# A change to a kernel

A Trainium2 kernel in Tile. Each change is traced through the code before it is run; then its result is given, and at the end why.

## The inputs

From the reference program:

~~~python
D_MODEL = 1024
BATCH = 1
SEQ = 2048
DEPTH = 1
CHUNK = 64
A_HEADS = 4
A_HEAD_DIM = 64
A_WIDTH = A_HEADS * A_HEAD_DIM
SGU_BLOCK = 128
B_WIDTH = 256
CONV_WIDTH = 31
C_HEADS = 8
C_HEAD_DIM = 64
C_WIDTH = C_HEADS * C_HEAD_DIM
DECAY_LORA = 64
ICLR_LORA = 64
MIX_WIDTH = A_WIDTH + B_WIDTH + C_WIDTH
PLE_DIM = 256
C_SHIFT_COLS = 3 * C_WIDTH + DECAY_LORA + ICLR_LORA
IN_COLS = 3 * A_WIDTH + 3 * B_WIDTH + C_SHIFT_COLS + C_WIDTH
RMS_EPS = 1e-6
LN_EPS = 1e-5
GN_EPS = 64e-5
DECAY_SCALE = math.exp(-0.5)
kernel_name = "hybrid_sgu_conformer_rwkv7_stream"
_drawn_inputs = setup_inputs
def setup_inputs(seed: int = 0) -> dict:
    key = jax.random.key(seed)
    ks = jax.random.split(key, 40)
    f32 = jnp.float32
    def nrm(k, shape, scale):
        return jax.random.normal(k, shape, f32) * scale
    def gain(k, shape):
        return 1.0 + 0.05 * jax.random.normal(k, shape, f32)
    L = DEPTH
    return {
        'x': nrm(ks[0], (BATCH, SEQ, D_MODEL), 1.0),
        'p': nrm(ks[1], (DEPTH, BATCH, SEQ, PLE_DIM), 1.0),
        'pre_norm_g': gain(ks[2], (L, D_MODEL)),
        'w_in': nrm(ks[3], (L, D_MODEL, IN_COLS), D_MODEL ** -0.5),
        'sgu_ln_g': gain(ks[4], (L, A_WIDTH)),
        'sgu_ln_b': nrm(ks[5], (L, A_WIDTH), 0.01),
        'sgu_w': nrm(ks[6], (L, A_HEADS, SGU_BLOCK, SGU_BLOCK), SGU_BLOCK ** -0.5),
        'sgu_b': 1.0 + nrm(ks[7], (L, A_HEADS, SGU_BLOCK), 0.1),
        'conv_w': nrm(ks[8], (L, CONV_WIDTH, B_WIDTH), CONV_WIDTH ** -0.5),
        'conv_b': nrm(ks[9], (L, B_WIDTH), 0.01),
        'conv_ln_g': gain(ks[10], (L, B_WIDTH)),
        'conv_ln_b': nrm(ks[11], (L, B_WIDTH), 0.01),
        'pw_w': nrm(ks[12], (L, B_WIDTH, B_WIDTH), B_WIDTH ** -0.5),
        'pw_b': nrm(ks[13], (L, B_WIDTH), 0.01),
        'shift_mu': jax.random.uniform(ks[14], (L, C_SHIFT_COLS), f32),
        'w0': nrm(ks[15], (L, C_WIDTH), 0.5),
        'w_up': nrm(ks[16], (L, DECAY_LORA, C_WIDTH), 0.5 * DECAY_LORA ** -0.5),
        'a0': nrm(ks[17], (L, C_WIDTH), 0.5),
        'a_up': nrm(ks[18], (L, ICLR_LORA, C_WIDTH), 0.5 * ICLR_LORA ** -0.5),
        'k_k': 0.85 + nrm(ks[19], (L, C_WIDTH), 0.05),
        'k_a': gain(ks[20], (L, C_WIDTH)),
        'r_k': nrm(ks[21], (L, C_HEADS, C_HEAD_DIM), 0.1),
        'lnx_g': gain(ks[22], (L, C_WIDTH)),
        'lnx_b': nrm(ks[23], (L, C_WIDTH), 0.01),
        'w_out': nrm(ks[24], (L, MIX_WIDTH, D_MODEL), MIX_WIDTH ** -0.5),
        'post_norm_g': gain(ks[25], (L, D_MODEL)),
        'ple_w': nrm(ks[26], (L, PLE_DIM, D_MODEL), PLE_DIM ** -0.5),
        'ple_gate_w': nrm(ks[27], (L, D_MODEL, D_MODEL), D_MODEL ** -0.5),
        'ple_gate_b': nrm(ks[28], (L, D_MODEL), 0.01),
    }
def setup_inputs(seed=0):
    import zlib
    import numpy as np
    out = dict(_drawn_inputs(seed))
    spreads = {}
    factors = {'sgu_ln_g': 4.287,
     'sgu_ln_b': 46.773,
     'conv_b': 8.0,
     'conv_ln_g': 4.609,
     'conv_ln_b': 59.558,
     'pw_b': 40.9,
     'k_k': 64.0,
     'lnx_b': 30.131,
     'ple_gate_b': 43.271,
     'sgu_b': 4.385,
     'w_up': 4.712,
     'k_a': 5.031,
     'lnx_g': 6.005}
    for name, (base, spread) in spreads.items():
        noise = np.random.default_rng([zlib.crc32(name.encode()), seed]).standard_normal(out[name].shape)
        drawn = base * np.exp(spread * noise) if base else spread * noise
        out[name] = __import__('jax').numpy.asarray(drawn.astype(out[name].dtype))
    for name, factor in factors.items():
        out[name] = (out[name] * factor).astype(out[name].dtype)
    return out
~~~

## The kernel

This version passes the check below. Parts that the changes do not touch are left out, as marked.

~~~python
import heapq
import math
from collections import defaultdict, deque
from contextlib import ExitStack
import concourse.bass as bass
import concourse.tile as tile
from concourse import mybir
from concourse.masks import make_identity
from concourse._compat import with_exitstack
F32 = mybir.dt.float32
F32R = mybir.dt.float32r
AF = mybir.ActivationFunctionType
ALU = mybir.AluOpType
AX = mybir.AxisListType
T = 2048
D = 1024
HT = 1024
DECAY = math.exp(-0.5)
RMS_EPS = 1e-6
LN_EPS = 1e-5
GN_EPS = 64e-5
V_PRE, V_MU, V_W0, V_A0, V_KK, V_KA, V_RK, V_LG, V_LB = 0, 8, 21, 25, 29, 33, 37, 41, 45
V_CB, V_CG, V_CBB, V_PB, V_SG, V_CW = 49, 51, 53, 55, 57, 59
V_N = 59 + 62
BUFS = {"L": 12, "mk": 8, "inv": 6, "w": 6, "jk": 1, "pg": 1, "ri": 1, "yc": 2, "yn": 1, "h": 2}
@with_exitstack
def hybrid_kernel(ctx, tc, x, x_t, w_in, vecs, wup, pw_w, sgu_wt, sgu_lnb, sgu_b,
                  w_out, post_g, p_t, ple_w, gate_w, gate_b, out):
    nc = tc.nc
    sb = ctx.enter_context(tc.tile_pool(name="sb", bufs=1))
    psp = ctx.enter_context(tc.tile_pool(name="ps", bufs=1, space=bass.MemoryType.PSUM))
    dr = ctx.enter_context(tc.tile_pool(name="dr", bufs=1, space=bass.MemoryType.DRAM))
    ab_s = dr.tile([4, 128, T], F32, name="ab_s")
    ar_s = dr.tile([32, 128, 4, 128], F32, name="ar_s")
    bk_s = dr.tile([32, 128, 4, 2, 64], F32, name="bk_s")
    v_s = dr.tile([T, 2, 4, 64], F32, name="v_s")
    bo_s = dr.tile([4, 128, T], F32, name="bo_s")
    sg_s = dr.tile([4, 128, T], F32, name="sg_s")
    mx_s = dr.tile([T, D], F32, name="mx_s")
    wo_s = dr.tile([8, 128, 2, 1024], F32, name="wo_s")
    w_s = dr.tile([29, 128, 2, 1024], F32, name="w_s")
    uid = [0]
    def nm(s):
        uid[0] += 1
        return f"{s}{uid[0]}"
    def new(tag, shape=(128, 1024), dt=F32):
        return sb.tile(list(shape), dt, tag=tag, bufs=BUFS[tag], name=nm(tag))
    def at(v):
        tc.cur_priority = int(v * 1000)
    def run(streams):
        heap = []
        for i, g in enumerate(streams):
            heapq.heappush(heap, (next(g), i, g))
        while heap:
            t, i, g = heapq.heappop(heap)
            at(t)
            try:
                heapq.heappush(heap, (next(g), i, g))
            except StopIteration:
                pass
    def zps():
        return psp.tile([128, 1024], F32, tag="z", bufs=2, name=nm("z"))
    def mps(shape=(128, 512), tag="m"):
        return psp.tile(list(shape), F32, tag=tag, bufs=2, name=nm(tag))
    epsr = sb.tile([128, 3], F32, name="epsr")
# ... lines 66 to 68 left out
    warm = sb.tile([128, 1], F32, name="warm")
    nc.scalar.activation(warm, epsr[:, 0:1], AF.Sqrt)
    ident = sb.tile([128, 128], F32, name="ident")
    make_identity(nc, ident)
    ones64 = sb.tile([128, 128], F32R, name="ones64")
    onesm = sb.tile([128, 128], F32R, name="onesm")
    mask = sb.tile([128, 128], F32, name="mask")
# ... lines 76 to 79 left out
    cen = sb.tile([128, 128], F32, name="cen")
# ... lines 81 to 93 left out
    unit = sb.tile([128, 62], F32, name="unit")
# ... lines 95 to 107 left out
    vc = sb.tile([128, V_N], F32, name="vc")
    nc.scalar.copy(vc, vps)
    om = sb.tile([128, 17], F32, name="om")
# ... lines 111 to 114 left out
    def col(i):
        return vc[:, i:i + 1]
# ... lines 117 to 121 left out
    def s_const():
# ... lines 123 to 131 left out
        for j in range(2):
            hi = slice(64 * j, 64 * j + 64)
            for lo in (0, 64):
                nc.scalar.copy(wup_h[lo:lo + 64, j], wup_t[hi])
            nc.gpsimd.tensor_tensor(out=wup_l[hi], in0=wup_t[hi], in1=wup_h[hi, j], op=ALU.subtract)
        nc.sync.dma_start(out=pw_t, in_=pw_w.rearrange("(k p) n -> p k n", p=128))
        yield 1.5
# ... lines 139 to 146 left out
    zl = sb.tile([128, 13], F32, name="zl")
    halo = sb.tile([128, 2, 30], F32, name="halo")
    nc.gpsimd.memset(halo, 0.0)
    pc = sb.tile([128, 32, 4], F32, name="pc")
    def rstd(dst, src, scale, eps_col, n):
        nc.scalar.activation(dst, src, AF.Sqrt, scale=scale, bias=epsr[:, eps_col:eps_col + 1])
        nc.vector.reciprocal(dst, dst)
    def norm_h(g):
        xt = []
        if g == 0:
            for i in range(4):
# ... lines 158 to 162 left out
                rs = sb.tile([128, 2], F32, tag="rs1", bufs=2, name=nm("rs"))
# ... lines 164 to 169 left out
        ssq = sb.tile([128, 4], F32, tag="ssq", bufs=2, name=nm("ssq"))
# ... lines 171 to 174 left out
        rs = sb.tile([128, 4], F32, tag="rs", bufs=2, name=nm("rs"))
# ... lines 176 to 183 left out
        for k2 in range(4):
# ... lines 185 to 188 left out
            xt += [xk[:, 0], xk[:, 1]]
        X[g] = (xt, rb[:, 1], nc.vector if g % 2 == 0 else nc.gpsimd)
    def parts(src, eng):
        hl = [new("mk", dt=F32R) for _ in range(2)]
        nc.scalar.copy(hl[0], src)
        eng.tensor_tensor(out=hl[1], in0=src, in1=hl[0], op=ALU.subtract)
        return hl
    def sums(ps, ones, hls, sl):
        n = 0
        for hl in hls:
            for t in hl:
                nc.tensor.matmul(ps, lhsT=ones, rhs=t[:, sl], start=(n == 0), stop=(n == 2 * len(hls) - 1))
                n += 1
    def recip(t):
        for g in range(4):
            nc.vector.reciprocal(t[:, g * 256:(g + 1) * 256], t[:, g * 256:(g + 1) * 256])
    def build_h(xr, t):
        h = new("h", (128, 2, 8, 512), F32R)
        if len(xr) == 4:
            for i, xi in enumerate(xr):
                sl = slice(i * 128, (i + 1) * 128)
                for b in range(2):
# ... lines 211 to 218 left out
                    nc.scalar.copy(h[:, 0, k4, sl], xb)
                    nc.vector.tensor_tensor(out=h[:, 1, k4, sl], in0=xb, in1=h[:, 0, k4, sl], op=ALU.subtract)
            return h
        xt, rb, eng = xr
        for k in range(8):
# ... lines 224 to 226 left out
            nc.vector.scalar_tensor_tensor(out=h[:, 1, k, :], in0=xt[k], scalar=col(V_PRE + k),
                                           in1=h[:, 0, k, :], op0=ALU.mult, op1=ALU.subtract)
        return h
    def load_w(*cts, tag="w"):
# ... lines 231 to 234 left out
        for wr, ct in zip(wrs, cts):
            ws = [new("w", dt=F32R) for _ in range(2)]
            nc.scalar.copy(ws[0], wr)
            nc.gpsimd.tensor_tensor(out=ws[1], in0=wr, in1=ws[0], op=ALU.subtract)
            for j in range(2):
                nc.sync.dma_start(out=w_s[ct, :, j], in_=ws[j].bitcast(F32))
            r.append(ws)
        return r if len(cts) > 1 else r[0]
    def again(ct):
        ws = [new("w", dt=F32R) for _ in range(2)]
        for j in range(2):
            nc.sync.dma_start(out=ws[j].bitcast(F32), in_=w_s[ct, :, j])
        return ws
    def gemm1(z, ws, h, g):
        n = 0
        for k in range(8):
            for a, b in ((0, 0), (0, 1), (1, 0)):
                nc.tensor.matmul(z[:, g * 512:(g + 1) * 512], lhsT=ws[a][:, k * 128:(k + 1) * 128],
                                 rhs=h[:, b, k, :], start=(n == 0), stop=(n == 23))
                n += 1
                yield 0.216
    def gemm(z, ws, h, g):
        for _ in gemm1(z, ws, h, g):
            pass
    def gemm_t(z, ws, h, first):
        def product(i, a, b, k, start, stop):
            nc.tensor.matmul(z[:, i * 256:(i + 1) * 256], lhsT=h[:, b, k, i * 128:(i + 1) * 128],
                             rhs=ws[k // 4][a][:, (k % 4) * 256:(k % 4 + 1) * 256], start=start, stop=stop)
        if first:
            for i in range(4):
                for n, (a, b) in enumerate(((0, 0), (0, 1), (1, 0))):
                    for k in range(8):
                        product(i, a, b, k, n == 0 and k == 0, n == 2 and k == 7)
            return
        for j in range(2):
            for k in range(8):
                for n, (i, a, b) in enumerate((i, a, b) for a, b in ((0, 0), (0, 1), (1, 0)) for i in (j, j + 2)):
                    product(i, a, b, k, k == 0 and n < 2, k == 7 and n > 3)
    def shift(j, half, z, tag="L"):
        o = new(tag)
        nc.scalar.activation(o, z, AF.Identity, scale=om[:, j:j + 1])
        nc.vector.scalar_tensor_tensor(out=o[:, 1:], in0=z[:, :HT - 1], scalar=col(V_MU + j), in1=o[:, 1:],
                                       op0=ALU.mult, op1=ALU.add)
        if half == 1:
            nc.vector.scalar_tensor_tensor(out=o[:, 0:1], in0=zl[:, j:j + 1], scalar=col(V_MU + j),
                                           in1=o[:, 0:1], op0=ALU.mult, op1=ALU.add)
        else:
            nc.scalar.copy(zl[:, j:j + 1], z[:, HT - 1:HT])
        return o
    def ch(t):
        return t.rearrange("p (c s) -> p c s", s=64)
    def split(dst_hi, dst_lo, src):
        nc.scalar.copy(dst_hi, src)
        nc.vector.tensor_tensor(out=dst_lo, in0=src, in1=dst_hi, op=ALU.subtract)
    ORDER = [2, 8, 3, 6, 24, 9, 7, 12, 16, 13, 20, 17, 21, 4, 14, 0, 18, 22, 15, 19, 5, 23, 1, 10, 11, 25, 26, 27, 28]
    NG = len(ORDER)
    NT = 6
    LORD = [2, 3] + [ct for ct in ORDER if ct not in (2, 3)]
    TG = {ct: i for i, ct in enumerate(ORDER)}
    W, Z, H, X = {}, {}, {}, {}
    XO = ((-1, -0.94, -0.92, -0.88, -0.86), (-0.84, -0.83, -0.82, -0.81, -0.8))
    def s_weights():
        for half in range(2):
            for n, ct in enumerate(LORD):
                if half == 0 and n < 3:
                    yield -0.95
                    if n == 0:
                        W[0, 2], W[0, 3] = load_w(2, 3, tag="inv")
                    elif n == 2:
                        yield -0.93
                        W[0, ct] = load_w(ct, tag="inv")
                elif half == 0:
                    yield n - 2.5
                    W[0, ct] = load_w(ct, tag="inv" if n == 2 else "w")
                elif n < NG - NT + 2:
                    yield NG + n - 2.5
                    W[1, ct] = again(ct)
    def s_wout():
        for k in range(8):
            yield NG + 14.3 + k
            wr = new("w")
            nc.sync.dma_start(out=wr, in_=w_out[k * 128:(k + 1) * 128, :])
            ws = [new("w", dt=F32R) for _ in range(2)]
            split(ws[0], ws[1], wr)
            for j in range(2):
                nc.sync.dma_start(out=wo_s[k, :, j], in_=ws[j].bitcast(F32))
    def s_x():
        for half in range(2):
            b0 = half * (NG - 3.5)
            for g in range(2):
                ng = norm_h(2 * half + g)
                for t in XO[g]:
                    yield b0 + t
                    next(ng, None)
    def s_gemm():
        for half in range(2):
            b0 = half * NG
            yield b0 - 0.79
            H[2 * half] = build_h(X[2 * half], b0 - 1)
            H[2 * half + 1] = build_h(X[2 * half + 1], b0 - 0.4)
            n = 0
            while n < (NG if half == 0 else NG - NT):
                two = half == 0 and n == NG - 2
                yield b0 + n
                cts = ORDER[n:n + 2] if two else ORDER[n:n + 1]
                for ct in cts:
                    Z[half, ct] = zps()
                if cts[0] in (2, 3):
                    gemm_t(Z[half, cts[0]], [W[half, 2], W[half, 3]], H[2 * half + cts[0] - 2],
                           half == 0 and cts[0] == 2)
                    n += 1
                    continue
                for g in range(2):
                    at(b0 + n + (g if two else 0))
                    for ct in cts:
                        gemm(Z[half, ct], W[half, ct], H[2 * half + g], g)
                n += len(cts)
    def s_lora(half, st):
        b0 = half * NG
        yield b0 + TG[24] + 0.1
        zz = Z[half, 24]
# ... lines 356 to 359 left out
        for j, tag in enumerate(("pg", "mk")):
            wa = new(tag, dt=F32R)
            hi, lo = slice(64 * j, 64 * j + 64), slice(64 - 64 * j, 128 - 64 * j)
            nc.scalar.copy(wa[hi], o[hi])
            nc.gpsimd.tensor_tensor(out=wa[lo], in0=o[hi], in1=wa[hi], op=ALU.subtract)
            st["wa"].append(wa)
    def s_conv(half, ct, st):
        b0 = half * NG
        yield b0 + TG[8 + ct] + 0.1
        at(b0 + TG[8 + ct] - 5)
# ... lines 370 to 386 left out
    def s_prep(half, p, st):
        b0 = half * NG
        t0 = half * HT
        yield b0 + TG[12 + p] - 0.6
# ... lines 391 to 424 left out
        for g in range(2):
            sp = mps()
            sums(sp, ones64, [hl], slice(g * 512, (g + 1) * 512))
            nc.vector.tensor_scalar(out=rn[:, g * 512:(g + 1) * 512], in0=sp, scalar1=1e-12, scalar2=None,
                                    op0=ALU.max)
        nc.scalar.activation(rn, rn, AF.Sqrt)
        recip(rn)
# ... lines 432 to 478 left out
    def silu_c(half, p):
        sg = new("pg")
        nc.scalar.activation(sg, Z[half, 25 + p], AF.Silu)
        nc.sync.dma_start(out=sg_s[p, :, half * HT:half * HT + HT], in_=sg)
    def s_silu(half):
        for p in range(4):
            b = half * NG + TG[25 + p]
            yield b + 0.1
            at(b - 5)
            silu_c(half, p)
    def s_sgu(half, st):
        b0 = half * NG
        t0 = half * HT
        vn = [new("mk", (128, 4, 256)) for _ in range(2)]
        mv = sb.tile([128, 8, 2], F32, tag="mv", bufs=2, name=nm("mv"))
        for g in range(2):
# ... lines 495 to 497 left out
            rs2 = sb.tile([128, 4], F32, tag="rs2", bufs=2, name=nm("rs2"))
            for i in range(4):
                bst = sb.tile([128, 6], F32, tag="st", bufs=4, name=nm("st"))
# ... lines 501 to 503 left out
            for i in range(4):
                nc.vector.tensor_scalar(out=vn[g][:, i, :], in0=zv[:, i, :], scalar1=mv[:, 4 * g + i, 0:1],
                                        scalar2=rs2[:, i:i + 1], op0=ALU.subtract, op1=ALU.mult)
        for ct in range(2):
            yield b0 + TG[4 + ct] + 0.1
# ... lines 509 to 530 left out
    def s_pw(half, st):
        b0 = half * NG
        t0 = half * HT
        yield b0 + NG - 8.5
        cv = [st["cv", ct] for ct in range(2)]
        hls = [parts(c, nc.vector) for c in cv]
        for g in range(2):
# ... lines 538 to 540 left out
            for ct in range(2):
                nc.vector.tensor_tensor(out=cv[ct][:, sl], in0=cv[ct][:, sl], in1=mp, op=ALU.subtract)
        yield b0 + NG - 7.6
        hls = []
        for ct in range(2):
# ... lines 546 to 549 left out
        for g in range(2):
# ... lines 551 to 553 left out
            nc.scalar.activation(rb[:, sl], vp, AF.Sqrt, bias=epsr[:, 1:2])
        yield b0 + NG - 7.0
        recip(rb)
        for ct in range(2):
            nc.vector.tensor_tensor(out=cv[ct], in0=cv[ct], in1=rb, op=ALU.mult)
            nc.scalar.activation(cv[ct], cv[ct], AF.Silu, scale=col(V_CG + ct), bias=col(V_CBB + ct))
        if half == 0:
            for ct in range(2):
# ... lines 562 to 564 left out
                for _ in pw_out(half, ct, st):
                    pass
    def pw_in(half, ct, st):
        st["gb", ct] = gb = new("pg")
        nc.scalar.activation(gb, Z[half, 10 + ct], AF.Silu)
    def pw_out(half, ct, st):
        gb = st["gb", ct]
        for g in range(2):
            sl = slice(g * 512, (g + 1) * 512)
            pp = mps(tag="c" if half == 0 else "m")
            for k in range(2):
                nc.tensor.matmul(pp, lhsT=pw_t[:, k, ct * 128:(ct + 1) * 128], rhs=st["cv", k][:, sl],
                                 start=(k == 0), stop=(k == 1))
            yield 1.72
            nc.vector.scalar_tensor_tensor(out=gb[:, sl], in0=pp, scalar=col(V_PB + ct), in1=gb[:, sl],
                                           op0=ALU.add, op1=ALU.mult)
        nc.sync.dma_start(out=ab_s[2 + ct, :, half * HT:half * HT + HT], in_=gb)
    S = []
    S += [s_weights(), s_wout(), s_x(), s_gemm(), s_silu(0), s_const()]
    for half in range(2):
        st = {}
        S += [s_lora(half, st), s_conv(half, 0, st), s_conv(half, 1, st)]
        S += [s_prep(half, p, st) for p in range(4)]
        S += [s_sgu(half, st), s_pw(half, st)]
    run(S)
    P2 = 2 * NG - NT
    wo = []
    def load_wo(b):
        wo.append(new("h", (128, 2, 4, 1024), F32R))
        for k in range(4):
            nc.sync.dma_start(out=wo[-1][:, :, k, :].bitcast(F32), in_=wo_s[4 * b + k])
    def tail():
        cts = ORDER[NG - NT:]
        for n, ct in enumerate(cts[:-2]):
            z = Z[1, ct] = zps()
            for g in range(2):
                yield from gemm1(z, W[1, ct], H[2 + g], g)
            if ct < 12:
                pw_in(1, ct - 10, st)
                yield from pw_out(1, ct - 10, st)
            else:
                silu_c(1, ct - 25)
            if n + 2 < NT:
                W[1, cts[n + 2]] = again(cts[n + 2])
        for ct in cts[-2:]:
            Z[1, ct] = zps()
        for g in range(2):
            for ct in cts[-2:]:
                yield from gemm1(Z[1, ct], W[1, ct], H[2 + g], g)
                if g == 1:
                    silu_c(1, ct - 25)
            load_wo(g)
        pg.append(new("pg"))
        nc.sync.dma_start(out=pg[0], in_=post_g.partition_broadcast(128))
    fq = deque()
    now = [0]
    forced = defaultdict(list)
    dq = deque()
    spent = [0.0]
    DB = 3.3
    def use(t):
        spent[0] += t
    def dve(t):
        while dq and t > 0:
            try:
                c = next(dq[0])
                t -= c
                use(c)
            except StopIteration:
                dq.popleft()
    def mix(gens, budget=0.0):
        done = owed = 0.0
        for g in gens:
            for c in g:
                owed += MIX * c
                if owed > 0.4:
                    for c in pad(owed):
                        done += c
                        owed -= c
        for _ in pad(budget - done):
            pass
    def fill(budget):
        at(P2 + 0.4 * now[0])
        spent[0] = 0.0
        dve(0.5)
        mix([g for k in sorted(forced) if k <= now[0] for g in forced.pop(k)], budget)
        dve(DB - spent[0])
        now[0] += 1
    def pad(t):
        f = now[0]
        while fq and t > 0 and fq[0][0] <= f:
            try:
                c = next(fq[0][1])
                t -= c
                yield c
            except StopIteration:
                fq.popleft()
    def wait(t):
        yield from pad(t)
    def hot():
        at(P2 + 0.4 * now[0] - 8)
    def load_chunk(u, s, i):
        if i == 0:
            u.update({"mk": [], "ar2": new("L", (128, 2, 4, 128)), "bk2": new("L", (128, 2, 4, 128))})
            u["ar"] = [u["ar2"][:, j] for j in range(2)]
            u["bk"] = [u["bk2"][:, j] for j in range(2)]
        c = 2 * s + i
        nc.sync.dma_start(out=u["ar"][i], in_=ar_s[c])
        nc.sync.dma_start(out=u["bk"][i], in_=bk_s[c].rearrange("p q k s -> p q (k s)"))
    def load_v(u, s):
        c = 2 * s
        uv2 = new("L", (128, 2, 2, 256))
        for par in range(2):
            lo = 64 * par
            if c == 0:
                nc.gpsimd.memset(uv2[lo:lo + 64, 0, par, :], 0.0)
            lo = 64 - lo
            for k in range(2):
                nc.sync.dma_start(out=uv2[lo:lo + 64, k, par, :],
                                  in_=v_s[(c + k) * 64:(c + k + 1) * 64, par].rearrange("t q d -> t (q d)"))
        u["uv"] = [uv2[:, 0], uv2[:, 1]]
    def scores(u, s, i, tag="m"):
        if i == 0:
            if s % 2 == 0:
                B[s // 2] = {"g": new("inv", (128, 2, 16, 32)), "mk": [], "ar": []}
            u["b"] = B[s // 2]
        g = u["b"]
        ci = 2 * (s % 2) + i
        ar, bk = u["ar"][i], u["bk"][i]
        mk = new("mk", (128, 2, 4, 128))
        u["mk"].append(mk)
        g["mk"].append(mk)
        g["ar"].append(ar)
        sp = [mps((128, 4, 128), t) for t in ("m", tag)]
        for p in range(4):
# ... lines 700 to 703 left out
        yield 1.0
        use(1.25)
        for par in range(2):
            nc.vector.tensor_tensor(out=mk[:, par], in0=sp[par],
                                    in1=mask.unsqueeze(1).to_broadcast([128, 4, 128]), op=ALU.mult)
        for q in range(4):
            par, s0 = q // 2, 32 * (q % 2)
            nc.scalar.copy(g["g"][32 * q:32 * q + 32, 0, 4 * ci:4 * ci + 4, :],
                           mk[32 * q:32 * q + 32, par, :, s0:s0 + 32])
    def turn(u, i):
        bk = u["bk"][i]
        tp = mps((128, 4, 128))
        for p in range(4):
            nc.tensor.transpose(tp[:, p, :], bk[:, p, :], ident)
        yield 0.45
        nc.scalar.copy(bk, tp)
    def inverse(g):
        tl, tn = g["g"][:, 0], g["g"][:, 1]
        w2 = new("inv", (128, 2, 16, 32))
        tmp, td = w2[:, 0], w2[:, 1]
        g["z"], g["td"], g["tn"] = tmp, td, tn
        ml = new("inv", (128, 32, 32))
        g["tt"] = tt = new("inv", (128, 16, 64))
        for q in (1, 3):
            nc.gpsimd.memset(tt[32 * q:32 * q + 32, :, 0:32], 0.0)
        for ci in range(4):
            for par in range(2):
                lo = 64 * par
                mk, ar = g["mk"][ci], g["ar"][ci]
                nc.gpsimd.tensor_copy(out=tt[lo:lo + 32, 4 * ci:4 * ci + 4, 32:64], in_=mk[lo:lo + 32, par, :, 32:64])
                nc.gpsimd.tensor_copy(out=mk[lo:lo + 64, par, :, 0:64], in_=ar[lo:lo + 64, :, 0:64])
        def work():
            nc.vector.transpose(out=ml.rearrange("l t s -> l (t s)"),
                                in_=tl.rearrange("p c t -> p t c").unsqueeze(2).to_broadcast([128, 32, 2, 16]))
            yield 2.0
            nc.vector.tensor_copy(out=tl, in_=tinit)
            yield 0.5
            for m in range(31, 0, -1):
                j0 = m // 2
                b = 14 if j0 >= 12 else 12 if j0 >= 8 else 10 if j0 >= 4 else 8
                rows = [(lo, hi, o) for lo, hi, o in ((max(b, j0), 16, 0), (j0, b, 8)) if lo < hi]
                for lo, hi, o in rows:
                    n = hi - lo
                    nc.vector.tensor_tensor(out=tmp[:, o:o + n, :m], in0=tl[:, lo:hi, m:m + 1].to_broadcast([128, n, m]),
                                            in1=ml[:, m, :m].unsqueeze(1).to_broadcast([128, n, m]), op=ALU.mult)
                    yield 0.15
                for lo, hi, o in rows:
                    n = hi - lo
                    nc.vector.tensor_tensor(out=tl[:, lo:hi, :m], in0=tl[:, lo:hi, :m], in1=tmp[:, o:o + n, :m],
                                            op=ALU.add)
                    yield 0.15
            nc.vector.transpose(out=td.rearrange("p c (j d) -> p j d c", d=2), in_=tl.rearrange("l j s -> l (j s)"))
            yield 1.0
            nc.vector.transpose(out=tn.rearrange("p c t -> p (c t)"), in_=td.rearrange("p c t -> p (c t)"))
            for q in range(4):
                s0 = 32 * (q % 2)
                nc.scalar.copy(tt[32 * q:32 * q + 32, :, s0:s0 + 32], td[32 * q:32 * q + 32])
            yield 0.7
        dq.append(work())
    def below1(g):
        dve(1e9)
        tn, tt, zs = g["tn"], g["tt"], g["z"]
        zp = mps((128, 16, 32))
        for cp in range(16):
            for par in range(2):
                lo = 64 * par
                nc.tensor.matmul(zp[lo + 32:lo + 64, cp, :], lhsT=tt[lo:lo + 32, cp, 32:64],
                                 rhs=tn[lo:lo + 32, cp, :], start=True, stop=True, tile_position=(lo, lo + 32))
        for par in range(2):
            lo = 64 * par + 32
            nc.scalar.copy(zs[lo:lo + 32], zp[lo:lo + 32])
        yield 1.0
    def below2(g):
        zs, td, tt = g["z"], g["td"], g["tt"]
        tp = mps((128, 16, 32))
        for cp in range(16):
            for par in range(2):
                lo = 64 * par
                nc.tensor.matmul(tp[lo:lo + 32, cp, :], lhsT=zs[lo + 32:lo + 64, cp, :],
                                 rhs=td[lo + 32:lo + 64, cp, :], start=True, stop=True, tile_position=(lo + 32, lo))
        for par in range(2):
            lo = 64 * par
            nc.scalar.copy(tt[lo:lo + 32, :, 32:64], tp[lo:lo + 32])
        yield 1.0
    def chain(s, u, i, state, yc):
        c = 2 * s + i
        ar, uv, mk, bt = u["ar"][i], u["uv"][i], u["mk"][i], u["bk"][i]
        hot()
        rs = mps((128, 2, 4, 64), tag="c")
        rp, sp = rs[:, 0], rs[:, 1]
        for p in range(4):
            for par in range(2):
# ... lines 796 to 799 left out
        nc.vector.tensor_copy(out=rc, in_=rp.rearrange("p q d -> p (q d)"))
        fill(BUD)
        hot()
        uy = mps((128, 2, 4, 64), tag="c")
# ... lines 804 to 817 left out
        nc.scalar.copy(uv[64:128, 1, :], up[64:128].rearrange("p q d -> p (q d)"))
        fill(BUD)
        hot()
        st2 = ring[:, 2 + (c + 1) % 2]
# ... lines 822 to 830 left out
                nc.tensor.matmul(yp[lo:lo + 64, p, :], lhsT=uv[:, par, p * 64:(p + 1) * 64],
                                 rhs=mk[:, par, p, 64:128], start=False, stop=True, skip_group_check=True)
        if c < 31:
            sv = st2.rearrange("p (q d) -> p q d", d=64)
            decay = pc[:, c, :].unsqueeze(2).to_broadcast([128, 4, 64])
            nc.vector.tensor_tensor(out=sv, in0=sp, in1=state.rearrange("p (q d) -> p q d", d=64), op=ALU.add)
            nuv = u["uv"][1] if i == 0 else U[s + 1]["uv"][0]
            for par in range(2):
                hi = slice(64 * par, 64 * par + 64)
                nc.vector.tensor_tensor(out=nuv[hi, par, :].rearrange("p (q d) -> p q d", d=64), in0=sv[hi],
                                        in1=decay[hi], op=ALU.mult)
            nc.gpsimd.tensor_tensor(out=sv, in0=sv, in1=decay, op=ALU.mult)
        nc.scalar.copy(yc[:, :, 64 * i:64 * i + 64], yp)
        fill(BUD)
        return st2
    F = {}
    def norm1(t, yc):
        yn = new("yn", (128, 512))
        yk = mps()
        for p in range(4):
            nc.tensor.matmul(yk[:, p * 128:(p + 1) * 128], lhsT=yc[:, p, :], rhs=cen, start=True, stop=True)
        yield 0.86
        nc.scalar.activation(yn, yk, AF.Square)
        dve(1.2)
        use(1.5)
        grs = sb.tile([128, 8], F32, tag="grs", bufs=2, name=nm("grs"))
        yh = yn.rearrange("t (h d) -> t h d", d=64)
        nc.vector.tensor_reduce(out=grs, in_=yh, op=ALU.add, axis=AX.X)
        nc.scalar.activation(grs, grs, AF.Sqrt, scale=1.0 / 64.0, bias=epsr[:, 2:3])
        dve(0.7)
        nc.vector.reciprocal(grs, grs)
        nc.vector.tensor_tensor(out=yh, in0=yk.rearrange("t (h d) -> t h d", d=64),
                                in1=grs.unsqueeze(2).to_broadcast([128, 8, 64]), op=ALU.mult)
        tsl = slice(t * 128, (t + 1) * 128)
        bs = new("w", (128, 2, 4, 128))
        nc.sync.dma_start(out=bs[:, 0], in_=bo_s[:, :, tsl].rearrange("q p t -> p q t"))
        nc.sync.dma_start(out=bs[:, 1], in_=sg_s[:, :, tsl].rearrange("q p t -> p q t"))
        oc = new("w", (128, 8, 128))
        nc.sync.dma_start(out=oc[:, 0:4, :], in_=ab_s[:, :, tsl].rearrange("q p t -> p q t"))
        F[t] = (yn, bs, oc)
    def norm2(t):
        yn, bs, oc = F[t]
        yt = mps((128, 4, 128))
        for p in range(4):
            nc.tensor.transpose(yt[:, p, :], yn[:, p * 128:(p + 1) * 128], ident)
        yield 0.43
        dve(0.4)
        use(1.1)
        for p in range(4):
            nc.vector.scalar_tensor_tensor(out=oc[:, 4 + p, :], in0=yt[:, p, :], scalar=col(V_LG + p),
                                           in1=bs[:, 0, p], op0=ALU.mult, op1=ALU.add)
        nc.gpsimd.tensor_tensor(out=oc[:, 4:8, :], in0=oc[:, 4:8, :], in1=bs[:, 1], op=ALU.mult)
        oT = [new("w", (128, 8, 128), F32R) for _ in range(2)]
        nc.scalar.copy(oT[0], oc)
        nc.gpsimd.tensor_tensor(out=oT[1], in0=oc, in1=oT[0], op=ALU.subtract)
        F[t] = oT
    def outgemm(t):
        tsl = slice(t * 128, (t + 1) * 128)
        oT = F[t]
        mx = zps()
        for k in range(8):
            for nh in range(2):
                for n, (a, b) in enumerate(((0, 0), (0, 1), (1, 0))):
                    nc.tensor.matmul(mx[:, nh * 512:(nh + 1) * 512], lhsT=oT[a][:, k, :],
                                     rhs=wo[k // 4][:, b, k % 4, nh * 512:(nh + 1) * 512],
                                     start=(k == 0 and n == 0), stop=(k == 7 and n == 2))
                    yield 0.216
        jk = new("jk")
        sq = sb.tile([128, 1], F32, tag="sq1", bufs=2, name=nm("sq"))
        nc.scalar.activation(jk, mx, AF.Square, accum_out=sq)
        nc.scalar.activation(sq, sq, AF.Sqrt, scale=1.0 / D, bias=epsr[:, 0:1])
        def scaled():
            nc.vector.reciprocal(sq, sq)
            nc.scalar.activation(jk, mx, AF.Copy, scale=sq)
            nc.sync.dma_start(out=mx_s[tsl, :], in_=jk)
        forced[now[0] + 1].insert(0, call(scaled))
    gw, gbt = {}, []
    def load_gate(k):
        if k == 10:
            gbb = new("L")
            nc.sync.dma_start(out=gbb, in_=gate_b.partition_broadcast(128))
            gbt.append(gbb)
            return
        if k == 4:
            gw["h"] = new("h", (128, 2, 4, 1024), F32R)
        if 4 <= k < 8:
            hl = [gw["h"][:, j, k - 4, :] for j in range(2)]
        else:
            hl = [new("mk" if k == 8 or k == 9 and j == 0 else "L", dt=F32R) for j in range(2)]
        wr = new("w")
        src = gate_w[k * 128:(k + 1) * 128, :] if k < 8 else ple_w[(k - 8) * 128:(k - 7) * 128, :]
        nc.sync.dma_start(out=wr, in_=src)
        gw[k] = hl
        gw["r", k] = wr
    def split_gate(k):
        if k < 10:
            use(1.25)
            split(gw[k][0], gw[k][1], gw.pop(("r", k)))
    G = {}
    def gate_in(i):
        tsl = slice(i * 128, (i + 1) * 128)
        x2 = new("inv")
        nc.sync.dma_start(out=x2, in_=mx_s[tsl, :])
        xi = new("inv")
        nc.sync.dma_start(out=xi, in_=x[tsl, :])
        pt = new("yn", (128, 2, 128))
        nc.sync.dma_start(out=pt, in_=p_t.rearrange("(k p) t -> p k t", p=128)[:, :, tsl])
        G[i] = (x2, xi, pt)
    def gate_x2(i):
        x2, xi, pt = G[i]
        nc.gpsimd.tensor_tensor(out=x2, in0=x2, in1=pg[0], op=ALU.mult)
        nc.vector.tensor_tensor(out=x2, in0=x2, in1=xi, op=ALU.add)
        pT = new("yc", (128, 2, 2, 128), F32R)
        split(pT[:, 0], pT[:, 1], pt)
        xT = [new("w", (128, 8, 128), F32R) for _ in range(2)]
        G[i] = (x2, pT, xT)
    def gate_tr(i):
        x2, pT, xT = G[i]
        for b in range(2):
            tp = mps((128, 4, 128))
            for k in range(4):
                nc.tensor.transpose(tp[:, k, :], x2[:, (4 * b + k) * 128:(4 * b + k + 1) * 128], ident)
            nc.scalar.copy(xT[0][:, 4 * b:4 * b + 4, :], tp)
            nc.vector.tensor_tensor(out=xT[1][:, 4 * b:4 * b + 4, :], in0=tp,
                                    in1=xT[0][:, 4 * b:4 * b + 4, :], op=ALU.subtract)
    def gate_mm(i):
        tsl = slice(i * 128, (i + 1) * 128)
        x2, pT, xT = G.pop(i)
        gbb = gbt[0]
        gz = zps()
        ot = new("inv")
        blocks = (range(4), range(4, 8)) if i == 0 else (range(8),)
        pps = []
        def pp_mm(nh):
            pp = mps(tag="c")
            pps.append(pp)
            n = 0
            for k in range(2):
                for a, b in ((0, 0), (0, 1), (1, 0)):
                    nc.tensor.matmul(pp, lhsT=pT[:, a, k, :], rhs=gw[8 + k][b][:, nh * 512:(nh + 1) * 512],
                                     start=(n == 0), stop=(n == 5))
                    n += 1
                    yield 0.216
        def tail_out(sl, z, pp):
            nc.vector.tensor_tensor(out=ot[:, sl], in0=z, in1=gbb[:, sl], op=ALU.add)
            nc.scalar.activation(ot[:, sl], ot[:, sl], AF.Sigmoid)
            nc.vector.tensor_tensor(out=ot[:, sl], in0=pp, in1=ot[:, sl], op=ALU.mult)
            nc.vector.tensor_tensor(out=ot[:, sl], in0=ot[:, sl], in1=x2[:, sl], op=ALU.add)
        for ks in blocks:
            last = ks[-1] == 7
            for nh in range(2):
                if ks[0] == 0:
                    yield from pp_mm(nh)
                w = 256 if i == 15 and nh == 1 else 512
                for c0 in range(512 * nh, 512 * nh + 512, w):
                    sl = slice(c0, c0 + w)
                    z = mps()[:, 0:w] if c0 == 768 else gz[:, sl]
                    for k in ks:
                        for n, (a, b) in enumerate(((0, 0), (0, 1), (1, 0))):
                            nc.tensor.matmul(z, lhsT=xT[a][:, k, :], rhs=gw[k][b][:, sl],
                                             start=(k == 0 and n == 0), stop=(k == 7 and n == 2))
                            yield 0.216
                    if last:
                        tail_out(sl, z, pps[nh][:, c0 % 512:c0 % 512 + w])
                        if i == 15:
                            nc.sync.dma_start(out=out[tsl, sl], in_=ot[:, sl])
            if not last:
                yield None
        if i < 15:
            nc.sync.dma_start(out=out[tsl, :], in_=ot)
    NS = 16
    BUD = 1.9
    MIX = 0.7
    U = [{} for _ in range(NS + 1)]
    B = {}
    def call(fn, *a):
        def g():
            fn(*a)
            return
            yield
        return g()
    pg = []
    with tc.manual_schedule(engines={mybir.EngineType.PE}):
        at(P2)
        ring = new("ri", (128, 4, 256))
        state = ring[:, 2]
        nc.gpsimd.memset(state, 0.0)
        for s in range(4):
            for i in range(2):
                load_chunk(U[s], s, i)
            if s == 0:
                load_v(U[0], 0)
        with tc.manual_schedule(engines={mybir.EngineType.DVE}):
            tl = tail()
            fq.append((0, tl))
            def go(t, *gens):
                at(P2)
                dve(0.5)
                mix(gens, t)
                dve(t - 0.5)
            go(9.75)
            for s in range(2):
                for i in range(2):
                    go(2.1, scores(U[s], s, i, "c"))
            inverse(B[0])
            for s in range(2):
                for i in range(2):
                    go(1.0, turn(U[s], i))
            for i in range(2):
                go(2.1, scores(U[2], 2, i, "c"))
                go(1.0, turn(U[2], i))
            go(12.0)
            go(1.7, below1(B[0]))
            go(1.1, below2(B[0]))
            for s in range(NS):
                f = now[0]
                at(P2 + 0.4 * f)
                if s + 1 < NS:
                    forced[f + 2].append(call(load_v, U[s + 1], s + 1))
                even = s % 2 == 0
                if s + 3 < NS:
                    un = U[s + 3]
                    forced[f + (0 if even else 1)].append(scores(un, s + 3, 0))
                    forced[f + (1 if even else 3)].append(scores(un, s + 3, 1))
                    if even:
                        forced[f + 1].append(call(inverse, B[s // 2 + 1]))
                    forced[f + (3 if even else 2)].append(turn(un, 0))
                    forced[f + (5 if even else 4)].append(turn(un, 1))
                if not even and s + 1 < NS:
                    forced[f + 5].append(below1(B[s // 2 + 1]))
                    forced[f + 6].append(below2(B[s // 2 + 1]))
                if s + 4 < NS:
                    un = U[s + 4]
                    forced[f + 3].append(call(load_chunk, un, s + 4, 0))
                    forced[f + 4].append(call(load_chunk, un, s + 4, 1))
                if s == NS - 2:
                    for n, k in enumerate((8, 9, 10, 0, 1, 2, 3)):
                        forced[f + 1 + n].append(call(load_gate, k))
                        forced[f + 2 + n].append(call(split_gate, k))
                    forced[f + 8].append(call(gate_in, 0))
                    forced[f + 10].append(call(gate_x2, 0))
                    forced[f + 12].append(call(gate_tr, 0))
                yc = new("yc", (128, 4, 128))
                for i in range(2):
                    state = chain(s, U[s], i, state, yc)
                f = now[0]
                forced[f + s % 2 * 2].append(norm1(s, yc))
                forced[f + 2 + s % 2 * 2].append(norm2(s))
                fq.append((f + (3 if s >= NS - 3 else 5) + s % 2 * 2, outgemm(s)))
                U[s].clear()
        P3 = P2 + 0.4 * now[0]
        gates = [gate_mm(0)]
        def upto(g):
            for c in g:
                if c is None:
                    return
        fill(BUD)
        while fq and fq[0][0] <= now[0] + 3:
            fill(BUD)
        now[0] += 1
        fill(0)
        upto(gates[0])
        now[0] += 4
        while fq or forced:
            fill(BUD)
        for k in range(4, 8):
            load_gate(k)
            split_gate(k)
        for i in range(16):
            at(P3 + 1.4 * i)
            g = gates[0] if i == 0 else gate_mm(i)
            for n, _ in enumerate(g):
                if n == 2 and i < 15:
                    gate_in(i + 1)
                    gate_x2(i + 1)
                if n == (18 if i == 0 else 36) and i < 15:
                    gate_tr(i + 1)
_TC = dict(schedule_with_timeline_sim=True)
_NAMES = ["x", "x_t", "w_in", "vecs", "wup", "pw_w", "sgu_wt", "sgu_lnb", "sgu_b",
          "w_out", "post_g", "p_t", "ple_w", "gate_w", "gate_b"]
def _layout(i):
    import numpy as np
    def c(a):
        return np.ascontiguousarray(a)
    def rows(a):
        return np.reshape(a, (-1, 128))
    vecs = np.concatenate(
        [rows(i[n]) for n in ("pre_norm_g", "shift_mu", "w0", "a0", "k_k", "k_a", "r_k", "lnx_g", "lnx_b",
                              "conv_b", "conv_ln_g", "conv_ln_b", "pw_b", "sgu_ln_g", "conv_w")], 0)
    w = i["w_in"][0].reshape(8, 128, 29, 128).transpose(2, 1, 0, 3).reshape(29, 128, 1024)
# ... lines 1121 to 1138 left out
def kernel(**inputs):
# ... lines 1140 to 1145 left out
    for name in _NAMES:
        a = laid[name]
        arrays[f"in_{name}_dram"] = a
        args.append(nc.dram_tensor(f"in_{name}_dram", a.shape, mybir.dt.from_np(a.dtype), kind="ExternalInput").ap())
    args.append(nc.dram_tensor("out_0_dram", (T, D), F32, kind="ExternalOutput").ap())
# ... lines 1151 to 1155 left out
~~~

## The check

Each version is built for the chip and then run in the instruction-level simulator with its race detector on. The run must end, and the outputs must be finite and agree with the reference within bounds. A version can fail by a data race, a semaphore race, a deadlock, NaN or inf, wrong values, a read of memory that it has not written, or a refusal by the build. The simulator fills memory that was never written with NaN and refuses most reads of bytes that still belong to an earlier tile. Tile gives a tile its slot at its first write; tiles of one tag take their slots in the order in which the code first writes them, while other ready work may be reordered; a deadlock over slots is found when the kernel is built.

## Change 1, to the kernel above

~~~diff
--- before.py
+++ after.py
@@ -311,7 +311,7 @@
                     W[1, ct] = again(ct)
     def s_wout():
         for k in range(8):
-            yield NG + 14.3 + k
+            yield NG + 2.3 + 1.5 * k
             wr = new("w")
             nc.sync.dma_start(out=wr, in_=w_out[k * 128:(k + 1) * 128, :])
             ws = [new("w", dt=F32R) for _ in range(2)]
@@ -621,7 +621,7 @@
     forced = defaultdict(list)
     dq = deque()
     spent = [0.0]
-    DB = 3.3
+    DB = (3.0, 3.0, 2.3)
     def use(t):
         spent[0] += t
     def dve(t):
@@ -645,16 +645,18 @@
             pass
     def fill(budget):
         at(P2 + 0.4 * now[0])
+        budget = max(budget, sum(q[2] for q in fq if q[0] <= now[0]) / 8)
         spent[0] = 0.0
         dve(0.5)
         mix([g for k in sorted(forced) if k <= now[0] for g in forced.pop(k)], budget)
-        dve(DB - spent[0])
+        dve(DB[now[0] % 3] - spent[0])
         now[0] += 1
     def pad(t):
         f = now[0]
         while fq and t > 0 and fq[0][0] <= f:
             try:
                 c = next(fq[0][1])
+                fq[0][2] -= c
                 t -= c
                 yield c
             except StopIteration:
@@ -746,12 +748,12 @@
                     n = hi - lo
                     nc.vector.tensor_tensor(out=tmp[:, o:o + n, :m], in0=tl[:, lo:hi, m:m + 1].to_broadcast([128, n, m]),
                                             in1=ml[:, m, :m].unsqueeze(1).to_broadcast([128, n, m]), op=ALU.mult)
-                    yield 0.15
+                    yield 0.135
                 for lo, hi, o in rows:
                     n = hi - lo
                     nc.vector.tensor_tensor(out=tl[:, lo:hi, :m], in0=tl[:, lo:hi, :m], in1=tmp[:, o:o + n, :m],
                                             op=ALU.add)
-                    yield 0.15
+                    yield 0.135
             nc.vector.transpose(out=td.rearrange("p c (j d) -> p j d c", d=2), in_=tl.rearrange("l j s -> l (j s)"))
             yield 1.0
             nc.vector.transpose(out=tn.rearrange("p c t -> p (c t)"), in_=td.rearrange("p c t -> p (c t)"))
@@ -869,20 +871,26 @@
         nc.sync.dma_start(out=oc[:, 0:4, :], in_=ab_s[:, :, tsl].rearrange("q p t -> p q t"))
         F[t] = (yn, bs, oc)
     def norm2(t):
+        while fq and fq[0][3] <= t - 2:
+            for _ in pad(0.3):
+                pass
         yn, bs, oc = F[t]
         yt = mps((128, 4, 128))
         for p in range(4):
             nc.tensor.transpose(yt[:, p, :], yn[:, p * 128:(p + 1) * 128], ident)
         yield 0.43
         dve(0.4)
-        use(1.1)
+        use(1.7)
         for p in range(4):
             nc.vector.scalar_tensor_tensor(out=oc[:, 4 + p, :], in0=yt[:, p, :], scalar=col(V_LG + p),
                                            in1=bs[:, 0, p], op0=ALU.mult, op1=ALU.add)
-        nc.gpsimd.tensor_tensor(out=oc[:, 4:8, :], in0=oc[:, 4:8, :], in1=bs[:, 1], op=ALU.mult)
+        nc.vector.tensor_tensor(out=oc[:, 4:8, :], in0=oc[:, 4:8, :], in1=bs[:, 1], op=ALU.mult)
         oT = [new("w", (128, 8, 128), F32R) for _ in range(2)]
         nc.scalar.copy(oT[0], oc)
-        nc.gpsimd.tensor_tensor(out=oT[1], in0=oc, in1=oT[0], op=ALU.subtract)
+        def low():
+            use(1.2)
+            nc.vector.tensor_tensor(out=oT[1], in0=oc, in1=oT[0], op=ALU.subtract)
+        forced[now[0] + 1].insert(0, call(low))
         F[t] = oT
     def outgemm(t):
         tsl = slice(t * 128, (t + 1) * 128)
@@ -999,7 +1007,7 @@
         if i < 15:
             nc.sync.dma_start(out=out[tsl, :], in_=ot)
     NS = 16
-    BUD = 1.9
+    BUD = 1.7
     MIX = 0.7
     U = [{} for _ in range(NS + 1)]
     B = {}
@@ -1022,7 +1030,7 @@
                 load_v(U[0], 0)
         with tc.manual_schedule(engines={mybir.EngineType.DVE}):
             tl = tail()
-            fq.append((0, tl))
+            fq.append([0, tl, 48 * 0.216 * NT, -2])
             def go(t, *gens):
                 at(P2)
                 dve(0.5)
@@ -1076,7 +1084,7 @@
                 f = now[0]
                 forced[f + s % 2 * 2].append(norm1(s, yc))
                 forced[f + 2 + s % 2 * 2].append(norm2(s))
-                fq.append((f + (3 if s >= NS - 3 else 5) + s % 2 * 2, outgemm(s)))
+                fq.append([f + (3 + s % 2 * 2 if s >= NS - 3 else 7), outgemm(s), 48 * 0.216, s])
                 U[s].clear()
         P3 = P2 + 0.4 * now[0]
         gates = [gate_mm(0)]
~~~

### Trace

1. The hunks in order:
 - `s_wout`: yields become `NG + 2.3 + 1.5 * k`, so 31.3 to 41.8 instead of 43.3 to 50.3. Touches tag `w` (6 slots) and DRAM `wo_s`.
 - `DB` becomes a tuple, indexed `DB[now[0] % 3]` in `fill`.
 - `fill` raises `budget` to at least the ready backlog over 8; `pad` subtracts from `fq[0][2]`.
 - `inverse` yields 0.135 instead of 0.15.
 - `norm2`: a new drain loop; two GpSimd operations move to VectorE; the write of `oT[1]` moves into `low`, queued in `forced[now[0] + 1]`.
 - `BUD` becomes 1.7.
 - `fq` entries become lists of four; `outgemm` starts at f+7 for s<13, otherwise at f+3 or f+5.

2. `s_wout` and tag `w`. In half 1, `again` runs at 26.5+n over LORD = 2, 3, 8, 6, 24, 9, and so on. The gemms at 29, 30, 31, 32 take 2, 8, 3, 6. Pairs 2, 3 and 8 fill six slots; 6 takes 8's slots. Gemm 31 frees pairs 2 and 3: four slots, for pair 24, `wr` and `ws[0]`. Can `ws[1]` block for ever? It waits for the gemm of 6 at 32, whose pair is already written and whose gemm needs nothing from `s_wout`. Pair 9 follows, needed only at 34. The trio needs three of six slots, and every pair ahead of it is freed by a gemm that uses pairs already written. The last trip, at 41.8, has the same shape. `wo_s` is first read by `load_wo` in `tail`, after all of `run(S)`. Other users of tag `w` in left-out lines are not judged. On the printed lines the slot order makes progress.

3. `DB`, list entries and bookkeeping. `DB` is used only in `fill`, and `go` does not touch it. Entries are read as `fq[0][0]`, `[1]`, `[2]`, `[3]`, and both appends supply four fields. `fq[0][2] -= c` follows `next`, which never changes `fq`. The tail also yields 1.72 four times, so its `[2]` may end about 6.9 below zero; `max(budget, ...)` absorbs that.

4. Can `while fq and fq[0][3] <= t - 2` spin in Python? `pad` does nothing if `fq[0][0] > now`. Each s makes six fills, so f_s = 6(s+1). `norm2(t)` runs at f_t+2 (even) or f_t+4 (odd).
 - t=0: the tail has id -2 and start 0, so it drains at now=8.
 - t=2: now=20; `outgemm(0)` started at 13.
 - t=15: now=100; `outgemm(13)` started at 84+5=89.
 Every entry that the loop must drain is eligible, so it ends. Neither queued generator contains `norm2`, so no generator re-enters itself.

5. Tail against `norm1(0)` at now=6. It takes `bs` and `oc`. The tail holds at most two weight pairs, since `again(cts[n + 2])` follows the gemm of `cts[n]`; that makes six. `norm2(0)` drains the tail before writing `oT[0]`, so the 27 and 28 pairs are released by matmuls already emitted. The drain also runs `load_wo`, before `outgemm(0)` at 13 reads `wo`.

6. Is `oT[1]` written before `outgemm` reads it? `low` runs one fill after `norm2`.
 - s=0: norm2 at 8, low at 9, outgemm at 13.
 - s=12: 80, 81, 85.
 - s=13: 88, 89, 89.
 - s=14: 92, 93, 93.
 - s=15: 100, 101, 101.
 In the equal cases `low` was put in with `insert(0, ...)`; only a yield-free `scaled` can come before it. `mix` reaches its first `pad` after a yield or at its end, and `dve(0.5)` pulls only `dq`. So in a normal fill `low` comes first.

7. The jump of `now` is a danger. After the loop now=96. If `while fq and fq[0][0] <= now[0] + 3` stopped at 97 with only `outgemm(15)` (start 101) left, `fill(0)` would use 98 and the jump would give 103. `norm2(15)` (key 100) would then queue `low` at 104, while the same fill's closing `pad` began `outgemm(15)`, reading an unwritten `oT[1]`. Does the loop stop at 97?

8. Count the steps of 0.216, with 48 per gemm; a budget of 1.7 gives 8. `outgemm(11)` takes 79 to 84, exactly 48. `outgemm(12)` starts at 85 and has 16 left before fill 89. With 13 added there are 64: about 8 leave about 56; fills 90, 91 and 92 leave about 48, 40 and 32. Fill 93 adds 14: about 80 steps, budget about 2.16, 10 taken; then 9, 8, 8 leave about 45. So `outgemm(14)` remains at now=97 with start 93, and 93 <= 100. Even with no older backlog, 14 could not fit 48 steps into fills 93 to 96 at about 8 each; forced work there has almost no yields to enlarge it. After fill 97 now is 98, and 101 <= 101 keeps the loop running until `fq` is empty. Thus fills 100 and 101 occur normally, and the bad path of step 7 is not reached. The last `scaled` is popped by `fill(0)`.

9. Slots of `w` near the end. At 90, live tiles are oT12 ×2, oT13 ×2, `wr` of gate 2, and `bs14`; `oc14` would be the seventh. It waits for outgemm(12), which ends in fill 90, or for `split_gate(2)` at 91; neither needs `oc14`. At 96 `gate_tr` takes two for `xT`, and oT13 is finished in that fill. At 98: xT ×2, oT14 ×2, bs15, oc15 make six. At 100 the multiply on VectorE frees bs15 for oT15[0].

10. At 101 `low(15)` needs a slot while xT ×2, oT14 ×2, oc15 and oT15[0] hold all six, and oc15 is read by `low` itself. Can VectorE stall with PE? About 13 steps of outgemm(14) remain and are emitted after `low`; PE is manually ordered. Those matmuls read oT14, `wo` and an `mx` whose slot was taken earlier, and `chain` is finished. None needs a VectorE instruction after `low`. PE finishes, oT14 is released, `low` proceeds, then outgemm(15) reads it. No cycle. In steady state the drain holds oT(t-2) out: oT(t-1) ×2, bs, oc and oT(t) ×2 make six.

11. Engine moves. `oc[:, 4:8, :]`, `bs[:, 1]` and `oT[0]` are SBUF tiles starting at partition 0, so both inputs share a quadrant; the Trainium skill's hang condition for two SBUF inputs in different quadrants is not met. The output to `F32R` is used on VectorE by `split` already. `low` closes over this `norm2`'s own `oc` and `oT`; `oc` is not released before `low` reads it, because that read is an accessor. Arithmetic is unchanged.

12. `inverse` pacing. Its `work` still drains entirely through `dve(1e9)` at the head of `below1`, so `tn` and `tt` are emitted before those matmuls whatever the yields or `DB` say.

13. Forecast: no fault was found on the printed lines. The riskiest new access is `outgemm(15)` reading `oT[1]`, closed by `forced[now[0] + 1].insert(0, call(low))` together with the loop on `fq[0][0] <= now[0] + 3` that prevents the jump. The residual risk is a slot deadlock in tag `w`, at 101 or through left-out users. The version should pass.

Verdict before the run: it passes the check (chance of passing: 82 in 100).

### Result

The version passed the check. It also gave the right result on a Trainium2 chip.

## Why change 1 passed

A near version deadlocked:

~~~text
DeadlockException: Deadlock detected!
Tile h699_6247 (needed by I-6248, InstDMACopy from kernel.py::595) is waiting for a slot of tag 'h' of pool 'sb' (bufs=2); all of that tag's slots are held by h346_2839, h672_5908.
Tile w675_5972 (needed by I-6008, InstTensorTensor from kernel.py::887) is waiting for a slot of tag 'w' of pool 'sb' (bufs=6); all of that tag's slots are held by w631_5341, w632_5342, w646_5571, w647_5572, w666_5863, w674_5971.
Tile m685_6057 (needed by I-6058, InstMatmult from kernel.py::717) is waiting for a slot of tag 'm' of pool 'ps' (bufs=2); all of that tag's slots are held by m680_6010, m681_6011.
[cut]
~~~

From that version to this one:

~~~diff
--- before.py
+++ after.py
@@ -646,4 +646,5 @@
     def fill(budget):
         at(P2 + 0.4 * now[0])
+        budget = max(budget, sum(q[2] for q in fq if q[0] <= now[0]) / 8)
         spent[0] = 0.0
         dve(0.5)
@@ -656,4 +657,5 @@
             try:
                 c = next(fq[0][1])
+                fq[0][2] -= c
                 t -= c
                 yield c
@@ -870,4 +872,7 @@
         F[t] = (yn, bs, oc)
     def norm2(t):
+        while fq and fq[0][3] <= t - 2:
+            for _ in pad(0.3):
+                pass
         yn, bs, oc = F[t]
         yt = mps((128, 4, 128))
@@ -1026,5 +1031,5 @@
         with tc.manual_schedule(engines={mybir.EngineType.DVE}):
             tl = tail()
-            fq.append((0, tl))
+            fq.append([0, tl, 48 * 0.216 * NT, -2])
             def go(t, *gens):
                 at(P2)
@@ -1080,5 +1085,5 @@
                 forced[f + s % 2 * 2].append(norm1(s, yc))
                 forced[f + 2 + s % 2 * 2].append(norm2(s))
-                fq.append((f + (3 + s % 2 * 2 if s >= NS - 3 else 7), outgemm(s)))
+                fq.append([f + (3 + s % 2 * 2 if s >= NS - 3 else 7), outgemm(s), 48 * 0.216, s])
                 U[s].clear()
         P3 = P2 + 0.4 * now[0]
~~~

The tightest place is tag `w` at `norm2(0)`. The tail's last two weight pairs fill four of six slots and `norm1(0)` takes two, for `bs` and `oc`. `oT[0]` can reuse `bs`; `oT[1]`, written by `low` on VectorE, needs a pair whose matmuls are done. Both PE and DVE run in code order, so those matmuls must not stand behind PE work that waits for VectorE work behind `low`.

`while fq and fq[0][3] <= t - 2` emits the rest of the tail (id -2) before `oT` is written. The list entries carry that id. The higher `budget` only shortens the remainder: by a count over the printed yields about 40 matmuls are still left at fill 8.

The near version lacks the loop. Its message fits: `w675_5972` (likely `oT[1]`) waits while `w631`, `w632`, `w646`, `w647` are likely the last weight pairs, `w666` is `oc` and `w674` is `oT[0]`. `m685_6057` (likely `turn`) waits on `m680`, `m681`, likely scores whose VectorE multiplies stand behind `low`. PE stops there before the remaining tail matmuls. `h699_6247`, likely `wo[1]`, waits behind them. The rule, from the code and the message: a slot's last readers must not stand, in engine order, behind work that needs that slot.

The trace in hindsight. Step 5 decided it: `norm2(0)` drains the tail before writing `oT[0]`, so the last pairs are freed by matmuls already emitted. Its count of six slots agrees with the near message. Recounted: `norm2(0)` at 8, `low` at 9; about 45 steps left at `now` 97, so the wrap-up loop continues and step 7's early read does not occur; about 13 steps left after fill 100. Step 13 ranks the `oT[1]` read order as riskiest, while the near run broke over slots of `w`, which it kept as a residual. The pass settles that doubt for fill 101 and for users of `w` in left-out lines, on which step 2 declined to judge.

To carry over. When work moves onto an engine that runs in code order and its output takes a slot of a full tag, list the slot holders and check that the last readers of at least one of them are emitted before any instruction, on their own engine, that waits for the moved work.
